# A change to a kernel

A Trainium2 kernel in Tile for eight cores. Each change is traced through the code before it is run; then its result is given, and at the end why.

## The inputs

From the reference program:

~~~python
D_MODEL = 1024
BATCH = 1
SEQ = 2048
DEPTH = 1
N_META = 16
D_MIX = D_MODEL
CONV_WIDTH = D_MIX // 4
HG_WIDTH = D_MIX // 2
HG_HEAD_DIM = 128
HG_HEADS = HG_WIDTH // HG_HEAD_DIM
POOL_WIDTH = D_MIX - CONV_WIDTH - HG_WIDTH
POOL_WINDOWS = (2, 4, 8, 16)
POOL_GROUPS = len(POOL_WINDOWS)
POOL_GROUP_DIM = POOL_WIDTH // POOL_GROUPS
SHORT_CONV_K = 3
FFN_CONV_K = 3
D_FF = 2816
CHUNK = 64
D_IN = 3 * CONV_WIDTH + 4 * HG_WIDTH + POOL_WIDTH
ALPHA = (2 * DEPTH) ** 0.25
BETA = (8 * DEPTH) ** -0.25
LN_EPS = 1e-5
RMS_EPS = 1e-6
F_FLOOR = 1e-30
SPLIT_SIZES = (CONV_WIDTH,) * 3 + (HG_WIDTH,) * 4 + (POOL_WIDTH,)
SPLIT_IDX = tuple(int(s) for s in np.cumsum(SPLIT_SIZES)[:-1])
kernel_name = "hymba_conv_hgrn2_pool_deepnorm"
_first_inputs = setup_float32
_narrow_inputs = setup_float32
~~~

The reference program's inputs, by name, type and shape, before any split over the cores:

~~~text
x: bfloat16 [1, 2048, 1024]
meta_tokens: bfloat16 [16, 1024]
hg_lower_bounds: bfloat16 [1, 512]
w_in: bfloat16 [1, 1024, 3072]
w_conv: bfloat16 [1, 256, 3]
w_pool: bfloat16 [1, 4, 64, 64]
pool_scale: bfloat16 [1, 256]
hg_norm_g: bfloat16 [1, 128]
w_o: bfloat16 [1, 1024, 1024]
ln1_g: bfloat16 [1, 1024]
ln1_b: bfloat16 [1, 1024]
w_up: bfloat16 [1, 1024, 5632]
w_ffn_conv: bfloat16 [1, 5632, 3]
b_ffn_conv: bfloat16 [1, 5632]
w_down: bfloat16 [1, 2816, 1024]
ln2_g: bfloat16 [1, 1024]
ln2_b: bfloat16 [1, 1024]
~~~

## The kernel

This version passes the check below. Parts that the changes do not touch are left out, as marked.

~~~python
import numpy as np
import ml_dtypes
import concourse.bass as bass
import concourse.tile as tile
from concourse import mybir
from concourse.libnrt import PhysicalAddress, get_dma_mask_from_physical, logical_to_physical_core_id
F32 = mybir.dt.float32
BF = mybir.dt.bfloat16
U8 = mybir.dt.uint8
ALU = mybir.AluOpType
ACTF = mybir.ActivationFunctionType
P = 128
HALO = 18
NT = 274
NY = 258
ALPHA = 2.0 ** 0.25
LN_EPS = 1e-5
RMS_EPS = 1e-6
F_FLOOR = 1e-30
WCOLS = 80
def input_shard_spec():
    return {}
def _core_table():
    t = np.zeros((8, P, WCOLS), np.float32)
    for c in range(8):
        for j in range(8):
            t[c, :, 16 + j] = 1.0 if j < c else 0.0
            t[c, :, 24 + j] = 0.0 if j < c else 1.0
        t[c, :64, 68] = 1.0 / 2
        t[c, 64:, 68] = 1.0 / 4
        t[c, :64, 69] = 1.0 / 8
        t[c, 64:, 69] = 1.0 / 15 if c == 0 else 1.0 / 16
        t[c, :64, 70] = 1.0 / 2
        t[c, 64:, 70] = 1.0 / 4
# ... lines 35 to 41 left out
def _masks():
    s = np.arange(P)[:, None]
    t = np.arange(P)[None, :]
    ms = [(s // 4 == t // 4) & (s <= t), (s // 16 == t // 16) & (s // 4 < t // 4), (s // 64 == t // 64) & (s // 16 < t // 16)]
    m = np.stack(ms, 1).astype(np.uint8)
    return np.repeat(m[:, :, None, :], 4, axis=2)
def _early_table():
    t = np.zeros((8, P, 34), np.float32)
    for c in range(8):
        if c:
            t[c, :HALO, :HALO] = np.eye(HALO)
            t[c, :, 18:34] = 8192.0
        else:
            t[c, HALO:HALO + 16, 2:18] = np.eye(16)
            t[c, :, 18:20] = 8192.0
    return t.astype(ml_dtypes.bfloat16)
def _rev(ap):
    dims = [list(d) for d in ap.ap]
    st, n = dims[-1]
    dims[-1] = [-st, n]
    return bass.AP(tensor=ap.tensor, offset=ap.offset + st * (n - 1), ap=dims)
def _address(logical, arm):
    return PhysicalAddress.from_phys(logical_to_physical_core_id(logical, arm.node_id_4), node_id=arm.node_id_4)
def _mask(src, dst, arm):
    return get_dma_mask_from_physical(logical_to_physical_core_id(src, arm.node_id_4), logical_to_physical_core_id(dst, arm.node_id_4))
def kernel(tc, ins, outs):
    nc = tc.nc
    out = outs[0]
    PSUM = bass.MemoryType.PSUM
    with (
        nc.allow_low_precision("bf16 compute"),
        tc.tile_pool(name="cst", bufs=1) as cst,
        tc.tile_pool(name="big", bufs=1) as big,
        tc.tile_pool(name="work", bufs=2) as work,
        tc.tile_pool(name="psum", bufs=8, space=PSUM) as psum,
    ):
        def ps(name):
            return psum.tile([P, 512], F32, tag="ps", name=name)
# ... lines 80 to 85 left out
        OFF_B, OFF_C, OFF_D = 49152, 98304, 114688
        x2 = ins["x"][0]
        ct = cst.tile([P, WCOLS], F32, name="ct")
        identt = cst.tile([P, P], BF, name="identt")
        onest = cst.tile([P, P], BF, name="onest")
        meant = cst.tile([P, P], BF, name="meant")
        aidentt = cst.tile([P, P], BF, name="aidentt")
        ident, ones, mean, aident = identt[:], onest[:], meant[:], aidentt[:]
        early = cst.tile([P, 34], BF, name="early")
        dg, hbig = early[0:HALO + 16, 0:18], early[:, 18:34]
        warm = cst.tile([P, P], BF, name="warm")
        nc.vector.memset(warm[:], 1.0)
        msk = cst.tile([P, 3, 512], U8, name="msk")
        xm = [big.tile([P, 1024], BF, offset=OFF_D + 2048 * i, name=f"xm{i}") for i in range(2)]
        xh = big.tile([HALO + 16, 1024], BF, offset=OFF_D + 4096, name="xh")
# ... lines 101 to 103 left out
        W = {}
        off = 0
        for nm, (c0, n) in cols.items():
            W[nm] = big.tile([P, 8, n], BF, offset=off, name=f"win_{nm}")
            off += 16 * n
        vecs = cst.tile([P, P], BF, name="vecs")
        fct = cst.tile([P, 384], BF, name="fct")
        nc.gpsimd.memset(vecs[:], 0.0)
        nc.gpsimd.memset(fct[:], 0.0)
        def load_w(nm, k0=0, k1=8, eng=nc.sync):
            c0, n = cols[nm]
            eng.dma_start(W[nm][:, k0:k1, :], w_in[:, k0:k1, c0:c0 + n])
        nc.gpsimd.dma_start(xh[HALO:HALO + 16, :], ins["meta_tokens"][:, :])
        nc.scalar.dma_start(identt[:], ident_d[:])
# ... lines 118 to 142 left out
        wpb = cst.tile([P, 2, P], BF, name="wpb")
# ... lines 144 to 149 left out
        nc.vector.memset(meant[:], 1.0 / 1024)
        nc.gpsimd.tensor_scalar(aident, ident, ALPHA, None, ALU.mult)
        zero = cst.tile([P, 1], F32, name="zero")
        nc.vector.memset(zero[:], 0.0)
        mhalf = cst.tile([P, 1], F32, name="mhalf")
        nc.vector.memset(mhalf[:], -0.5)
        epsr = cst.tile([P, 2], F32, name="epsr")
        nc.vector.memset(epsr[:, 0:1], RMS_EPS)
        nc.vector.memset(epsr[:, 1:2], LN_EPS)
        def region(start, end):
            at = [start]
            def alloc(name, shape, dtype):
                n = int(np.prod(shape[1:])) * mybir.dt.size(dtype)
                t = big.tile(shape, dtype, offset=at[0], name=name)
                at[0] += (n + 63) // 64 * 64
                assert at[0] <= end, (name, at[0] - end)
                return t
            return alloc
        E = mybir.EngineType
# ... lines 169 to 171 left out
        NB = 288
        fg = bt("fg", [P, 4, NB], F32)
        R = bt("R", [P, 4, 272], F32)
# ... lines 175 to 177 left out
        KB = [[dt(f"K{i}", [P, 4, NB], BF) for i in range(4)]]
# ... lines 179 to 206 left out
        def table_set(name, after):
            t = nc.scalar.preload_act_table_set(name)
            for a in after:
                tc.add_manual_dep(t.ins, a.ins.name, nosync, reason="table set follows the last user of the one before")
            return t
        def behind(inst, t):
            tc.add_manual_dep(inst.ins, t.ins.name, nosync, reason="uses the table set")
            return inst
        tw = ps("warm")
        def warmup(n):
            for _ in range(n):
                nc.tensor.matmul(tw[:].rearrange("p (a b) -> p a b", a=4), warm[:], warm[:].unsqueeze(1).to_broadcast([P, 4, P]), start=True, stop=True)
        xT = cst.tile([P, 8, NT], BF, name="xT")
        def xm_tr(T):
            c0 = HALO + T * P
            for k0, n in ((0, 2), (2, 2), (4, 4)):
                pt = psum.tile([P, n, P], BF, tag="ps", name="pt")
                for k in range(n):
                    nc.tensor.transpose(pt[:, k, :], xm[T][:, (k0 + k) * P:(k0 + k + 1) * P], ident)
                (nc.vector.tensor_copy if k0 < 4 else nc.scalar.copy)(xT[:, k0:k0 + n, c0:c0 + P], pt[:])
        nc.scalar.preload_act_table_set("sigmoid_and_others")
        with tc.manual_schedule(engines={E.PE}):
# ... lines 229 to 232 left out
            for k in range(8):
                nc.tensor.matmul(phv[:, k, :], xh[:, k * P:(k + 1) * P], dg, start=True, stop=True)
            nc.vector.tensor_copy(xT[:, :, 0:HALO], phv)
            xm_tr(1)
            warmup(1)
        A = [late("A0", [P, 4, NT], BF), late("A1", [P, 4, P + HALO], BF), late("A2", [P, 4, 32], BF)]
        for a in A:
            nc.gpsimd.memset(a[:], 0.0)
        def inproj(w, m, c0=0):
            t = ps("pin")
            for k in range(8):
                nc.tensor.matmul(t[:, c0:NT], W[w][:, k, m * P:(m + 1) * P], xT[:, k, c0:NT], start=(k == 0), stop=(k == 7))
            return t
# ... lines 246 to 248 left out
        for k0, k1 in ((0, 1), (1, 2), (2, 4), (4, 6), (6, 8)):
            for h in range(4):
                for k in range(k0, k1):
                    nc.tensor.matmul(tf[h][:, 0:NT], W["f"][:, k, h * P:(h + 1) * P], xT[:, k, :], start=(k == 0), stop=(k == 7))
                    if k == 0:
                        nc.tensor.matmul(tf[h][:, 0:16], ones, hbig, start=False, stop=False, skip_group_check=True)
        for h in range(4):
            sigs.append(nc.scalar.activation(fg[:, h, 0:NT], tf[h][:, 0:NT], ACTF.Sigmoid))
            sigs.append(nc.scalar.activation(K0[:, h, 0:NT], tf[h][:, 0:NT], ACTF.Sigmoid, scale=-1.0))
            nc.vector.tensor_scalar(fg[:, h, 0:NT], fg[:, h, 0:NT], F_FLOOR, None, ALU.max)
            nc.vector.tensor_tensor_scan(_rev(R[:, h, 0:271]), _rev(fg[:, h, 1:272]), zero[:].to_broadcast([P, 271]), 1.0, ALU.mult, ALU.add)
            nc.vector.tensor_mul(kd[:, h, 0:272], K0[:, h, 0:272], R[:, h, :])
# ... lines 261 to 271 left out
        def itok_mm(c):
            t = ps("pi")
            for k in range(8):
                nc.tensor.matmul(t[:], xT[:, k, 128 * c:128 * c + 128], W["i"][:, k, :], start=(k == 0), stop=(k == 7))
            nc.scalar.copy(itok[c][:], t[:])
        def kd_tr(c):
            t = psum.tile([P, 4, P], BF, tag="ps", name="ptk")
            for h in range(4):
                nc.tensor.transpose(t[:, h, :], kd[:, h, C0[c]:C0[c] + 128], ident)
            nc.scalar.copy(kdT[c][:], t[:])
# ... lines 282 to 284 left out
        ti = psum.tile([P, 4, P], BF, tag="ps", name="ti")
# ... lines 286 to 299 left out
        def ksteps(lev, u, nblk, dec):
            for j in (1, 2, 3):
                s = KB[lev][j - 1]
                d = KB[lev][j]
                if u < 16:
                    sv = s[:].rearrange("p h (n b) -> p (h n) b", b=4 * u)
                    dv = d[:].rearrange("p h (n b) -> p (h n) b", b=4 * u)
                    D_ = dec[:, :, j:j + 1].to_broadcast([P, nblk, j * u])
                    nc.vector.tensor_mul(dv[:, :, 0:j * u], sv[:, :, 0:j * u], D_)
                    nc.scalar.copy(dv[:, :, j * u:j * u + u], KB[lev][0][:].rearrange("p h (n b) -> p (h n) b", b=4 * u)[:, :, j * u:j * u + u])
                else:
                    sv = s[:, :, 0:256].rearrange("p h (n b) -> p h n b", b=4 * u)
                    dv = d[:, :, 0:256].rearrange("p h (n b) -> p h n b", b=4 * u)
                    D_ = dec[:, :, :, j:j + 1].to_broadcast([P, 4, 4, j * u])
                    nc.vector.tensor_mul(dv[:, :, :, 0:j * u], sv[:, :, :, 0:j * u], D_)
        def kcopy(lev, u, j):
            dv = KB[lev][j][:, :, 0:256].rearrange("p h (n b) -> p h n b", b=4 * u)
            sv = KB[lev][0][:, :, 0:256].rearrange("p h (n b) -> p h n b", b=4 * u)
            nc.gpsimd.tensor_copy(dv[:, :, :, j * u:j * u + u], sv[:, :, :, j * u:j * u + u])
# ... lines 319 to 332 left out
        def evac(lev, c, t, b, t0):
            n = 128 if c < 2 else 32
            r = slice(128 - n, 128)
            def v(x):
                x = x[:, :, 0:n]
                return x[:, :, t0:n] if b >= n else x.rearrange("p h (m b) -> p h m b", b=b)[:, :, :, t0:b]
            m = msk[r, lev, :].rearrange("p (h t) -> p h t", h=4)[:, :, 128 - n:128]
            t = t[r, 0:4 * n].rearrange("p (h t) -> p h t", h=4)
            nc.vector.copy_predicated(v(A[c][r]), v(m), v(t))
        vt = cst.tile([P, 4, 64], F32, name="vt")
        gs = late("gs", [P, 4, NY], BF)
        silus = []
        def gate(h):
            t = inproj("g", h, 16)
            silus.append(behind(nc.scalar.activation(gs[:, h, :], t[:, 16:NT], ACTF.Silu), t_silu))
        def block4(c):
            n, k0 = (128 if c < 2 else 32), C0[c]
            t0 = k0 + 128 - n
            t = ps("pA")
            for h in range(4):
                for j in range(4):
                    nc.tensor.matmul(t[:, h * n + j:(h + 1) * n:4], KB[0][j][:, h, k0:k0 + 128], Q[:, h, t0 + j:t0 + n:4], start=True, stop=True)
            evac(0, c, t, 128, 0)
        with tc.manual_schedule(engines={E.PE}):
# ... lines 357 to 369 left out
        def later(inst):
            tc.add_manual_dep(inst.ins, trig.ins.name, mybir.DependencyInfo(mybir.DependencyClass.Sync, mybir.DependencyReason.DATA), reason="weights queue behind the exchange")
        wo = big.tile([P, 8, 1024], BF, offset=OFF_C, name="wo")
        later(nc.sync.dma_start(wo[:], ins["w_o"][0].rearrange("(k p) n -> p k n", p=P)))
        w_up = ins["w_up"][0].rearrange("(k p) (g n) -> p k g n", p=P, g=2)
        WU = {}
        def load_up(c, o):
            WU[c] = big.tile([P, 8, 2, 256], BF, offset=o, name=f"wup{c}")
            for g in range(2):
                later(nc.sync.dma_start(WU[c][:, :, g, :], w_up[:, :, g, 256 * c:256 * c + 256]))
        for c in range(4):
            load_up(c, OFF_B + 8192 * c)
        l2g = cst.tile([P, 512], BF, name="l2g")
        l2b = cst.tile([P, 512], BF, name="l2b")
# ... lines 384 to 386 left out
        avg = cst.tile([P, 3, P], F32, name="avg")
        later(nc.sync.dma_start(avg[:], avg_d[:]))
        l2gq = cst.tile([P, 256], BF, name="l2gq")
        l2bq = cst.tile([P, 256], BF, name="l2bq")
# ... lines 391 to 393 left out
        with tc.manual_schedule(engines={E.PE}):
            block4(1)
            block4(2)
            pv_ = psum.tile([P, 4, P], BF, tag="ps", name="pv_")
# ... lines 398 to 404 left out
        def fcw(jj, tp):
            return vt[:, 1 + tp, jj:jj + 1]
        def wcv(m, tp):
            return vt[:, 1 + tp, 44 + m:45 + m]
# ... lines 409 to 413 left out
        yT = big.tile([P, 8, NY], BF, offset=0, name="yT")
        QC = dt("QC", [P, 4, HALO], BF)
        QF = dt("QF", [P, 4, 256], BF)
        QCF = dt("QCF", [P, 4, HALO], BF)
# ... lines 418 to 428 left out
        with tc.manual_schedule(engines={E.PE, E.DVE, E.Pool, E.Activation}):
            for c in range(3):
                n, k0 = (128 if c < 2 else 32), C0[c]
                t0 = k0 + 128 - n
                t = ps("pA")
                for h in range(4):
                    for j in (1, 2, 3):
                        o_ = t[:, h * n:(h + 1) * n].rearrange("p (m b) -> p m b", b=16)[:, :, 4 * j:4 * j + 4]
                        r_ = Q4[:, h, t0:t0 + n].rearrange("p (m b) -> p m b", b=16)[:, :, 4 * j:4 * j + 4]
                        nc.tensor.matmul(o_, KB[1][j - 1][:, h, k0:k0 + 128], r_, start=True, stop=True)
                evac(1, c, t, 16, 4)
            for j in (1, 2, 3):
# ... lines 441 to 470 left out
            nc.vector.tensor_mul(wgt[:], wgt[:], mk)
            def diag(eng, h, j):
                w_ = wgt[:, h, j:j + 1]
                if eng == 0:
                    nc.vector.tensor_scalar(dgm[:, min(h, 2), j, :], ident, w_, None, ALU.mult)
                elif eng == 1:
                    nc.scalar.mul(dgm[:, min(h, 2), j, :], ident, w_)
                else:
                    nc.gpsimd.tensor_scalar(dgm[:, min(h, 2), j, :], ident, w_, None, ALU.mult)
            pvs = []
            def pool_in(m):
                t = inproj("p", m)
                v = bt2(f"pv{m}", [P, NT], F32)
                nc.scalar.copy(v[:], t[:, 0:NT])
                pvs.append(v)
# ... lines 486 to 491 left out
            for h in range(4):
                nc.tensor.matmul(t[:, h * 32 + 16:h * 32 + 32], KB[2][0][:, h, 160:288], Q16[:, h, 272:288], start=True, stop=True)
            evac(2, 2, t, 128, 16)
            for c in range(2):
                c0 = 128 * c
                t = ps("pA")
                for h in range(4):
                    for j in (1, 2, 3):
                        o_ = t[:, h * 128:(h + 1) * 128].rearrange("p (m b) -> p m b", b=64)[:, :, 16 * j:16 * j + 16]
                        r_ = Q16[:, h, c0:c0 + 128].rearrange("p (m b) -> p m b", b=64)[:, :, 16 * j:16 * j + 16]
                        nc.tensor.matmul(o_, KB[2][j - 1][:, h, c0:c0 + 128], r_, start=True, stop=True)
                evac(2, c, t, 64, 16)
            t = ps("pAx")
            tv = t[:].rearrange("p (c h t) -> p c h t", c=2, h=4)
            for c in range(2):
                for h in range(4):
                    nc.tensor.matmul(tv[:, c, h, :], K64[:, h, 128 * c:128 * c + 128], Q64[:, h, 128 * c + 64:128 * c + 128], start=True, stop=True)
            tx = tv
            t = ps("pAB")
            tab = t[:].rearrange("p (h t) -> p h t", h=4)
            for h in range(4):
                nc.tensor.matmul(tab[:, h, :], K128[:, h, 0:128], Q128[:, h, 128:256], start=True, stop=True)
            t = ps("pAC")
            tv = t[:, 0:8 * HALO].rearrange("p (c h t) -> p c h t", c=2, h=4)
            for h in range(4):
                nc.tensor.matmul(tv[:, 0, h, :], K128[:, h, 0:128], QC[:, h, :], start=True, stop=True)
                nc.tensor.matmul(tv[:, 1, h, :], K128[:, h, 128:256], Q64[:, h, 256:NT], start=True, stop=True)
            pool_in(1)
            nc.scalar.copy(A[0][:, :, 128:256], tab)
            nc.scalar.copy(A[0][:, :, 256:NT], tv[:, 0])
            nc.scalar.copy(A[1][:, :, 128:146], tv[:, 1])
            for c in range(2):
                nc.scalar.copy(A[c][0:64, :, 64:128], tx[0:64, c])
            fins = []
            for m in range(2):
                v = pvs[m]
                s = work.tile([P, NT], F32, name="pl_s", tag="w", bufs=10)
                s2 = bt2("pl_s2", [P, NT], F32) if m == 0 else work.tile([P, NT], F32, name="pl_s2", tag="w", bufs=10)
                nc.gpsimd.tensor_add(s[:, 1:NT], v[:, 1:NT], v[:, 0:NT - 1])
                if m == 0:
                    nc.gpsimd.tensor_add(s2[64:128, 3:NT], s[64:128, 3:NT], s[64:128, 1:NT - 2])
                    nc.gpsimd.tensor_copy(s2[0:64, 3:NT], s[0:64, 3:NT])
                    fins.append(s2)
                else:
                    nc.gpsimd.tensor_add(s2[:, 3:NT], s[:, 3:NT], s[:, 1:NT - 2])
                    s8 = work.tile([P, NT], F32, name="pl_s8", tag="w", bufs=10)
                    nc.gpsimd.tensor_add(s8[:, 7:NT], s2[:, 7:NT], s2[:, 3:NT - 4])
                    s16 = bt2("pl_s16", [P, NT], F32)
                    nc.gpsimd.tensor_add(s16[64:128, 16:NT], s8[64:128, 16:NT], s8[64:128, 8:NT - 8])
                    nc.gpsimd.tensor_copy(s16[0:64, 16:NT], s8[0:64, 16:NT])
                    fins.append(s16)
            def conv_a(m):
                tcc = inproj("c", 2 + m, 14)
                cc_s = work.tile([P, NT], F32, name="cc_s", tag="w", bufs=10)
                nc.scalar.copy(cc_s[:, 14:NT], tcc[:, 14:NT])
                return cc_s
            def conv_b(m, cc_s):
                tcv = inproj("c", 4 + m, 14)
                pr = work.tile([P, NT], F32, name="pr", tag="w", bufs=10)
                nc.vector.tensor_mul(pr[:, 14:NT], cc_s[:, 14:NT], tcv[:, 14:NT])
                cv = work.tile([P, NY], F32, name="cv", tag="w", bufs=10)
                nc.scalar.mul(cv[:], pr[:, 16:NT], wcv(m, 2))
                return pr, cv
            def conv_c(m, tp, pr, cv):
                nc.vector.scalar_tensor_tensor(cv[:], pr[:, 14 + tp:NT - 2 + tp], wcv(m, tp), cv[:], ALU.mult, ALU.add)
            def conv_d(m, cv):
                tcb = inproj("c", m, 16)
                nc.vector.tensor_mul(yT[:, m, :], cv[:], tcb[:, 16:NT])
            cc0 = conv_a(0)
            cc1 = conv_a(1)
            for h, j in ((1, 5), (1, 6), (3, 4), (3, 5), (3, 6)):
                diag(1, h, j)
            pd = [work.tile([P, NY], BF, name="pl_d", tag="wb", bufs=5) for m in range(2)]
            def pool_d(m):
                fin, v, d = fins[m], pvs[m], pd[m]
                nc.vector.scalar_tensor_tensor(d[:], fin[:, 16:NT], ct[:, 70 + m:71 + m], v[:, 16:NT], ALU.mult, ALU.subtract)
            def pool_e(m):
                fin, v, d = fins[m], pvs[m], pd[m]
                nc.vector.scalar_tensor_tensor(d[:, 0:1], fin[:, 16:17], ct[:, 68 + m:69 + m], v[:, 16:17], ALU.mult, ALU.subtract)
            acc = bt2("acc", [P, P], F32)
            def acc_step(j):
                sj, wj = srecv[:, j, 256:384], wgt[:, 2, j:j + 1]
                if j == 0:
                    nc.vector.tensor_scalar(acc[:], sj, wj, None, ALU.mult)
                else:
                    nc.vector.scalar_tensor_tensor(acc[:] if j < 6 else Sin[:, 256:384], sj, wj, acc[:], ALU.mult, ALU.add)
            acc_step(0)
            pool_d(0)
            acc_step(1)
            pool_e(0)
            for j in (2, 3, 4):
                acc_step(j)
            x0 = conv_b(0, cc0)
            acc_step(5)
            x1_ = conv_b(1, cc1)
            acc_step(6)
            conv_c(0, 1, *x0)
            def pool_m(m):
                t2 = ps("ppool")
                nc.tensor.matmul(t2[:, 0:NY], wpb[:, m, :], pd[m][:], start=True, stop=True)
                nc.scalar.mul(yT[:, 6 + m, :], t2[:, 0:NY], psc[:, m:m + 1])
            for hs, follow in (((0, 1), lambda: (pool_m(0), pool_d(1))), ((3,), lambda: (pool_e(1), conv_c(0, 0, *x0), conv_c(1, 1, *x1_), conv_c(1, 0, *x1_)))):
                t = ps("pSin")
                h0 = min(hs)
                for h in hs:
                    for j in range(7):
                        nc.tensor.matmul(t[:, 128 * (h - h0):128 * (h - h0) + 128], dgm[:, min(h, 2), j, :], srecv[:, j, 128 * h:128 * h + 128], start=(j == 0), stop=(j == 6))
                nc.vector.tensor_copy(Sin[:, 128 * h0:128 * h0 + 128 * len(hs)], t[:, 0:128 * len(hs)])
                follow()
            to = [ps(f"po{h}") for h in range(4)]
            for h in range(4):
                t = to[h]
                hs = slice(128 * h, 128 * h + 128)
                nc.tensor.matmul(t[:, 16:NT], itok[0][:, hs], A[0][:, h, 16:NT], start=True, stop=False, skip_group_check=True)
                nc.tensor.matmul(t[:, 128:NT], itok[1][:, hs], A[1][:, h, :], start=False, stop=False, skip_group_check=True)
                nc.tensor.matmul(t[:, 256:NT], itok[2][:, hs], A[2][:, h, 0:HALO], start=False, stop=False, skip_group_check=True)
            for h in range(4):
                t = to[h]
                hs = slice(128 * h, 128 * h + 128)
                nc.tensor.matmul(t[:, 16:256], Sin[:, hs], QF[:, h, 16:256], start=False, stop=False, skip_group_check=True)
                nc.tensor.matmul(t[:, 256:NT], Sin[:, hs], QCF[:, h, :], start=False, stop=True, skip_group_check=True)
            pool_m(1)
        with tc.manual_schedule(engines={E.PE, E.DVE, E.Activation}):
            lnx = []
            og = [bt2(f"og{h}", [P, NY], F32) for h in range(4)]
            def rms_a(h):
                t = to[h]
                sq = work.tile([P, NY], BF, name="sq", tag="wb", bufs=5)
                nc.scalar.activation(sq[:], t[:, 16:NT], ACTF.Square)
                nc.vector.tensor_mul(og[h][:], t[:, 16:NT], gs[:, h, :])
                return sq
            def rms_b(hs, sqs):
                rl = [work.tile([P, NY], F32, name="rl", tag="w", bufs=10) for h in hs]
                for h, r in zip(hs, rl):
                    t2 = ps("pss")
                    nc.tensor.matmul(t2[:, 0:NY], ones, sqs[h][:], start=True, stop=True)
                    behind(nc.scalar.activation(r[:], t2[:, 0:NY], ACTF.Ln, bias=epsr[:, 0:1], scale=1.0 / 128), t_ln)
                for r in rl:
                    lnx.append(behind(nc.scalar.activation(r[:], r[:], ACTF.Exp, scale=-0.5), t_ln))
                return rl
            def rms_c(h, rl):
                nc.vector.scalar_tensor_tensor(yT[:, 2 + h, :], og[h][:], gno, rl[:], ALU.mult, ALU.mult)
            sqs = [rms_a(h) for h in range(4)]
            conv_d(0, x0[1])
            rls = rms_b((0, 1), sqs)
            conv_d(1, x1_[1])
            rls += rms_b((2, 3), sqs)
            for h in range(4):
                rms_c(h, rls[h])
        for c in (4, 5):
            load_up(c, OFF_B + 8192 * c)
        for c in range(6, 11):
            load_up(c, 8192 * (c - 5))
        HW = NY // 2
        ln = region(OFF_D + 8192, OFF_D + 45056)
        z = ln("z", [P, 8, NY], BF)
        zsq = ln("zsq", [P, 8, NY], BF)
        x1 = big.tile([P, 8, NY], BF, offset=OFF_D + 56320, name="x1")
        KO = (6, 7, 0, 1, 2, 3, 4, 5)
        GRP = ((0, 1, 2), (3, 4, 5), (6, 7))
        tmq = [None, None]
        def zsum(t, H, fs):
            n, f0, f1 = len(fs), fs[0], fs[-1] + 1
            cs = slice(H * HW, H * HW + HW)
            nc.vector.scalar_tensor_tensor(z[:, f0:f1, cs], xT[:, f0:f1, 16 + H * HW:16 + H * HW + HW], ALPHA,
                                           t[:, 0:HW * n].rearrange("p (f t) -> p f t", t=HW), ALU.mult, ALU.add)
            nc.scalar.activation(zsq[:, f0:f1, cs], z[:, f0:f1, cs], ACTF.Square)
        def mix_mm(t, H, i_, f, ks):
            for k in ks:
                nc.tensor.matmul(t[:, i_ * HW:i_ * HW + HW], wo[:, k, f * P:(f + 1) * P], yT[:, k, H * HW:H * HW + HW], start=(k == KO[0]), stop=(k == KO[7]))
        def stats(H, g):
            cs = slice(H * HW, H * HW + HW)
            if g == 0:
                t = ps("pst")
                tmq[H] = (t[:, 0:HW], t[:, 256:256 + HW])
            tm, tq = tmq[H]
            for f in GRP[g]:
                nc.tensor.matmul(tm, mean, z[:, f, cs], start=(f == 0), stop=(f == 7), skip_group_check=True)
                nc.tensor.matmul(tq, mean, zsq[:, f, cs], start=False, stop=(f == 7), skip_group_check=True)
        ZP = [[ln(f"zp{v}{i}", [P, HW], BF) for i in range(3)] for v in range(2)]
        MS = ln("ms", [P, HW], F32)
        def pair(v, i, eng):
            a = (z, zsq)[v]
            eng.tensor_add(ZP[v][i][:], a[:, 2 * i, 0:HW], a[:, 2 * i + 1, 0:HW])
        def stats0(i):
            if i == 0:
                t = ps("pst")
                tmq[0] = (t[:, 0:HW], t[:, 256:256 + HW])
            a, b = (ZP[0][i][:], ZP[1][i][:]) if i < 3 else (z[:, i + 3, 0:HW], zsq[:, i + 3, 0:HW])
            nc.tensor.matmul(tmq[0][0], mean, a, start=(i == 0), stop=(i == 4), skip_group_check=True)
            nc.tensor.matmul(tmq[0][1], mean, b, start=False, stop=(i == 4), skip_group_check=True)
        ND = [[ln(f"zn{H}{g}", [P, 2, HW], F32) for g in range(4)] for H in range(2)]
        RS = [ln(f"rs{H}", [P, HW], F32) for H in range(2)]
        M2 = [ln(f"m2{H}", [P, HW], F32) for H in range(2)]
        def rstd(H):
            tm, tq = tmq[H]
            rs, m2 = RS[H], M2[H]
            nc.scalar.activation(m2[:], tm, ACTF.Square)
            if H == 0:
                nc.scalar.copy(MS[:], tm)
            nc.vector.tensor_sub(rs[:], tq, m2[:])
            nc.vector.tensor_scalar(rs[:], rs[:], 0.0, None, ALU.max)
            behind(nc.scalar.activation(rs[:], rs[:], ACTF.Ln, bias=epsr[:, 1:2]), t_ln)
            lnx.append(behind(nc.scalar.activation(rs[:], rs[:], ACTF.Exp, scale=-0.5), t_ln))
        def center(H, g):
            nc.vector.tensor_sub(ND[H][g][:], z[:, 2 * g:2 * g + 2, H * HW:H * HW + HW], tmq[H][0].unsqueeze(1).to_broadcast([P, 2, HW]))
        def scale(H, g):
            zn, cs = ND[H][g], slice(H * HW, H * HW + HW)
            nc.vector.tensor_mul(zn[:], zn[:], RS[H][:].unsqueeze(1).to_broadcast([P, 2, HW]))
            f = 2 * g
            nc.scalar.activation(x1[:, f, cs], zn[:, 0, :], ACTF.Identity, bias=l1b[:, f:f + 1], scale=l1g[:, f:f + 1])
            nc.gpsimd.tensor_scalar(x1[:, f + 1, cs], zn[:, 1, :], l1g[:, f + 1:f + 2], l1b[:, f + 1:f + 2], ALU.mult, ALU.add)
        WD = [big.tile([P, 11, 1024], BF, offset=OFF_D + 22528 * i, name=f"wdn{i}") for i in range(2)]
        w_dn = ins["w_down"][0].rearrange("(j p) n -> p j n", p=P)
        act = big.tile([P, 22, 256], BF, offset=OFF_D + 45056, name="act")
        def up_mm(t, j, g, c0, n, ks=range(8)):
            wt = WU[j // 2]
            o = (j % 2) * P
            for k in ks:
                nc.tensor.matmul(t[:, c0:c0 + n], wt[:, k, g, o:o + P], x1[:, k, c0:c0 + n], start=(k == 0), stop=(k == 7))
        pre = {}
        NPRE = 3
        def up_pre(H, ks, banks):
            for b in banks:
                up_mm(pre[b], b[0], b[1], H * HW, HW, ks)
        with tc.manual_schedule(engines={E.PE, E.DVE, E.Activation, E.Pool}):
            tg = [ps("pmix") for f in range(6)]
            for ks in (KO[0:3], KO[3:6]):
                for f in range(6):
                    mix_mm(tg[f], 0, 0, f, ks)
            for f in range(6):
                mix_mm(tg[f], 0, 0, f, KO[6:8])
                zsum(tg[f], 0, (f,))
                if f in (1, 3):
                    pair(0, f // 2, nc.gpsimd)
                    pair(1, f // 2, nc.gpsimd)
            pair(0, 2, nc.vector)
            t = ps("pmix")
            for i_, f in enumerate(GRP[2]):
                mix_mm(t, 0, i_, f, KO)
            zsum(t, 0, GRP[2])
            pair(1, 2, nc.vector)
            t10 = ps("pmix")
            mix_mm(t10, 1, 0, 0, KO)
            stats0(0)
            stats0(1)
            mix_mm(t10, 1, 1, 1, KO[0:4])
            stats0(2)
            stats0(3)
            stats0(4)
            mix_mm(t10, 1, 1, 1, KO[4:8])
            mix_mm(t10, 1, 2, 2, KO)
            rstd(0)
            for g in (2, 3):
                nc.gpsimd.tensor_sub(ND[0][g][:], z[:, 2 * g:2 * g + 2, 0:HW], MS[:].unsqueeze(1).to_broadcast([P, 2, HW]))
            center(0, 0)
            zsum(t10, 1, GRP[0])
            center(0, 1)
            t11 = ps("pmix")
            for i_, f in enumerate(GRP[1]):
                mix_mm(t11, 1, i_, f, KO)
            t12 = ps("pmix")
            for i_, f in enumerate(GRP[2]):
                mix_mm(t12, 1, i_, f, KO)
            stats(1, 0)
            scale(0, 0)
            scale(0, 1)
            zsum(t11, 1, GRP[1])
            zsum(t12, 1, GRP[2])
            scale(0, 2)
            scale(0, 3)
            banks = [(j, g) for j in range(NPRE) for g in range(2)] + [(NPRE, 0)]
            for b in banks:
                pre[b] = ps("pup")
            up_pre(0, (0, 1, 2, 3), banks[0:3])
            stats(1, 1)
            stats(1, 2)
            rstd(1)
            up_pre(0, (0, 1, 2, 3), banks[3:5])
            up_pre(0, (4, 5), banks[0:5])
            up_pre(0, range(6), banks[5:])
            up_pre(0, (6, 7), banks)
            center(1, 0)
            center(1, 1)
            scale(1, 0)
            center(1, 2)
            scale(1, 1)
            center(1, 3)
            scale(1, 2)
            scale(1, 3)
            t_silu2 = table_set("silu_and_others", lnx)
            for k in (0, 2, 4, 6):
                up_pre(1, (k, k + 1), banks)
        PIECES = tuple((32 * q, 32) for q in range(8))
        NQ = len(PIECES)
        NX = NQ - 1
        SPLIT = (0, 14, 14, 14, 14, 14, 14, 12)
        obl = cst.tile([P, 256], BF, name="obl")
        xr, xc, off = [], [], 0
        for t0, n in PIECES[:NX]:
            xr.append(big.tile([P, 8 * n // P, P], BF, offset=off, name=f"xr{len(xr)}"))
            xc.append(big.tile([P, 8 * n // P, P // n, n], BF, offset=OFF_C + off, name=f"xc{len(xc)}"))
            off += 16 * n
        assert off <= 8192
        def tokens_first(q):
            t0, n = PIECES[q]
            nc.gpsimd.tensor_copy(xc[q][:], x1[:, :, 2 + t0:2 + t0 + n].rearrange("p (h f) t -> p f h t", h=P // n))
            nc.sync.dma_start_transpose(xr[q][:], xc[q][:].rearrange("p f h t -> p (f h t)"))
        for i in range(2):
            nc.sync.dma_start(WD[i][:], w_dn[:, 11 * i:11 * i + 11, :])
        silus2 = []
        def glu(j, u):
            sl = work.tile([P, 256], F32, name="sl", tag="w", bufs=10)
            silus2.append(behind(nc.scalar.activation(sl[:], u[0][:], ACTF.Silu), t_silu2))
            (nc.gpsimd if j < 20 else nc.vector).tensor_mul(act[:, j, :], sl[:], u[1][:])
        with tc.manual_schedule(engines={E.DVE, E.Activation}):
            before = None
            for j in range(22):
                tt = []
                for g in range(2):
                    if (j, g) in pre:
                        tt.append(pre[j, g])
                    else:
                        tt.append(ps("pup"))
                        up_mm(tt[g], j, g, 0, NY)
                u = []
                for g in range(2):
                    jj = 22 * g + j
                    a = work.tile([P, 256], F32, name=f"u{g}", tag="w", bufs=10)
                    nc.scalar.activation(a[:], tt[g][:, 2:NY], ACTF.Identity, bias=fcb[:, jj:jj + 1], scale=fcw(jj, 2))
                    nc.vector.scalar_tensor_tensor(a[:], tt[g][:, 1:NY - 1], fcw(jj, 1), a[:], ALU.mult, ALU.add)
                    nc.vector.scalar_tensor_tensor(a[:], tt[g][:, 0:256], fcw(jj, 0), a[:], ALU.mult, ALU.add)
                    u.append(a)
                if before:
                    glu(*before)
                if 3 <= j < 3 + NX:
                    tokens_first(j - 3)
                before = (j, u)
            glu(*before)
            rt = cst.tile([P, 2], F32, name="rt")
            nc.scalar.activation(rt[:, 0:1], epsr[:, 1:2], ACTF.Abs_reciprocal_sqrt)
        gat, off = [], OFF_B
        for q, (t0, n) in enumerate(PIECES):
            gat.append(big.tile([P, 8, 8 * n], BF, offset=off, name=f"gat{q}"))
            off += 128 * n
        mvs = [cst.tile([P, 11], F32, name=f"mv{q}") for q in range(NQ)]
        for mv in mvs:
            nc.gpsimd.memset(mv[:], 1.0)
            nc.gpsimd.memset(mv[:, 2:3], LN_EPS)
        def down(t, q, js):
            t0, n = PIECES[q]
            w = 8 * n
            ts = slice(t0, t0 + n)
            for j in js:
                for h in range(P // n):
                    nc.tensor.matmul(t[n * h:n * h + n, 0:w], act[:, j, ts], WD[j // 11][:, j % 11, w * h:w * h + w],
                                     start=(j == 0), stop=(j == 21), tile_position=(0, n * h))
                if j == 19 and q >= NX:
                    for f in range(w // P):
                        for h in range(P // n):
                            nc.tensor.matmul(t[n * h:n * h + n, f * P:(f + 1) * P], x1[:, h * w // P + f, 2 + t0:2 + t0 + n], aident,
                                             start=False, stop=False, tile_position=(0, n * h))
        def ln2_a(q, t):
            st = work.tile([P, 6], F32, name="st")
            nc.vector.bn_stats(st[:], t[:, 0:8 * PIECES[q][1]])
            mv = mvs[q]
            nc.vector.bn_aggr(mv[:, 0:2], st[:])
            m, c = P // PIECES[q][1] - 1, 72 if PIECES[q][1] == 64 else 73
            nc.vector.tensor_scalar(bass.AP(tensor=mv.tensor, offset=mv[:, 3:4].offset, ap=[list(mv[:, 3:4].ap[0]), [m + 2, 2], [1, m]]),
                                    ct[:, c:c + m].unsqueeze(1).to_broadcast([P, 2, m]), mv[:, 0:1], None, ALU.mult)
            return mv
        lst = cst.tile([P, 12], F32, name="lst")
        eps2 = cst.tile([P, 2], F32, name="eps2")
        nc.gpsimd.memset(eps2[:, 0:1], 0.0)
        nc.gpsimd.memset(eps2[:, 1:2], 2 * LN_EPS)
        def ln2_last(t):
            th = ps("ph2")
            for h in range(4):
                o = slice(32 * h, 32 * h + 32)
                nc.tensor.matmul(th[o, 0:2], avg[:, 1, o], eps2[:], start=True, stop=False, tile_position=(0, 32 * h))
            nc.vector.bn_stats(lst[:, 0:6], t[:, 0:256])
            nc.vector.tensor_tensor(lst[:, 7:11:3], lst[:, 1:5:3], lst[:, 1:5:3], ALU.mult)
            for i, (a, w) in enumerate(((2, 2), (5, 2), (1, 1), (4, 1))):
                for h in range(4):
                    o = slice(32 * h, 32 * h + 32)
                    src, c = (lst[:, a:a + 1], 1) if w == 2 else (lst[:, a:a + 7:6], 0)
                    nc.tensor.matmul(th[o, c:2], avg[:, w, o], src, start=False, stop=i == 3, tile_position=(0, 32 * h))
            r2 = work.tile([P, 20], F32, name="r2")
            nc.vector.tensor_scalar(r2[:, 17:18], th[:, 0:1], th[:, 0:1], th[:, 1:2], ALU.mult, ALU.subtract)
            nc.vector.tensor_scalar(r2[:, 18:19], r2[:, 17:18], -1.0, LN_EPS, ALU.mult, ALU.max)
            nc.scalar.activation(r2[:, 19:20], r2[:, 18:19], ACTF.Abs_reciprocal_sqrt)
            y = work.tile([P, 256], F32, name="y32")
            nc.vector.scalar_tensor_tensor(y[:], t[:, 0:256], th[:, 0:1], l2gq[:], ALU.subtract, ALU.mult)
            return y, r2
        def ln2_b(q, t, mv):
            n = PIECES[q][1]
            w = 8 * n
            th = ps("ph2")
            np_ = P // n
            for h in range(np_):
                o = slice(n * h, n * h + n)
                nc.tensor.matmul(th[o, 0:2 * np_ + 3], avg[:, 0, o], mv[:, 0:2 * np_ + 3], start=True, stop=True, tile_position=(0, n * h))
            r2 = work.tile([P, 20], F32, name="r2")
            nc.vector.tensor_copy(r2[:, 0:2 * np_ + 3], th[:, 0:2 * np_ + 3])
            nc.vector.scalar_tensor_tensor(r2[:, 11:12 + np_], r2[:, 1:np_ + 2], 1.0, r2[:, np_ + 2:2 * np_ + 3], ALU.mult, ALU.mult, accum_out=r2[:, 18:19])
            nc.gpsimd.tensor_tensor(r2[:, 19:20], r2[:, 18:19], mhalf[:], ALU.pow)
            y = work.tile([P, w], F32, name=f"y{n}")
            nc.vector.scalar_tensor_tensor(y[:], t[:, 0:w], r2[:, 0:1], (l2g if n == 64 else l2gq)[:], ALU.subtract, ALU.mult)
            return y, r2
        def ln2_c(q, y, r2):
            ob = gat[q][:, 0] if q < NQ - 1 else obl[:]
            if q < NQ - 2:
                nc.scalar.mul(y[:], y[:], r2[:, 19:20])
                nc.gpsimd.tensor_add(ob, y[:], (l2b if PIECES[q][1] == 64 else l2bq)[:])
                return ob
            nc.vector.scalar_tensor_tensor(ob, y[:], r2[:, 19:20], (l2b if PIECES[q][1] == 64 else l2bq)[:], ALU.mult, ALU.add)
            return ob
        with tc.collective(replica_groups=[list(range(8))], shared_outs=[g_[:] for g_ in gat], sems=NQ) as cc:
            def send(q, ob):
                for arm in tc.SwitchCoreId([E.Pool], n=256):
                    rank, first = arm.logical % 8, arm.logical - arm.logical % 8
                    if rank:
                        cc.remote_dma(gat[q][:, rank], ob, remote_sem=cc.sems[q], pid=_address(first, arm).pnc,
                                      routing_id=_address(first, arm).rid, dma_engine_mask=_mask(first + rank, first, arm))
                    elif q == 0:
                        cc.wait_entry_barrier(synchronizes=[])
                    elif q == NQ - 1:
                        nc.gpsimd.dma_start(rows(q)[:, :, 0], obl[:])
            def rows(q):
                t0, n = PIECES[q]
                return out[0].rearrange("(r t) (h f) -> h t r f", r=8, f=8 * n)[:, t0:t0 + n]
            def store(qs):
                for arm in tc.SwitchCoreId([E.Pool, E.SP, E.Activation] if NQ - 1 in qs else [E.Pool, E.SP], n=256):
                    first = arm.logical - arm.logical % 8
                    if arm.logical == first:
                        for q in qs:
                            n = PIECES[q][1]
                            r0 = 1 if q == NQ - 1 else 0
                            cc.wait_inc(cc.sems[q], sum(bin(_mask(first + r, first, arm)).count("1") for r in range(1, 8)), acquire=[gat[q][:]])
                            for h in range(P // n):
                                (nc.sync if q < NQ - 2 else (nc.sync, nc.scalar, nc.sync, nc.gpsimd if q == NQ - 1 else nc.scalar)[h]).dma_start(rows(q)[h][:, r0:8], gat[q][n * h:n * h + n, r0:8])
            with tc.manual_schedule(engines={E.PE, E.DVE}):
                prev = None
                for q in range(NQ):
                    t = ps('pd')
                    down(t, q, range(SPLIT[q]))
                    if prev:
# ... lines 939 to 943 left out
                    if q < NX:
                        w = 8 * PIECES[q][1]
                        tz = big.tile([P, w], F32, offset=OFF_C + 8192 + 2048 * (q % 2), name=f"tz{q}")
                        nc.vector.scalar_tensor_tensor(tz[:], xr[q][:].rearrange("p f t -> p (f t)"), ALPHA, t[:, 0:w], ALU.mult, ALU.add)
                        t = tz
                    prev = (t, ln2_a(q, t)) if q < NQ - 1 else None
                yr = ln2_last(t)
                send(NQ - 1, ln2_c(NQ - 1, *yr))
            store((NQ - 2, NQ - 1))
~~~

## The check

Each version is built for the chip and then run in the instruction-level simulator with its race detector on. The run must end, and the outputs must be finite and agree with the reference within bounds. A version can fail by a data race, a semaphore race, a deadlock, NaN or inf, wrong values, a read of memory that it has not written, or a refusal by the build. The simulator fills memory that was never written with NaN and refuses most reads of bytes that still belong to an earlier tile. Tile gives a tile its slot at its first write; tiles of one tag take their slots in the order in which the code first writes them, while other ready work may be reordered; a deadlock over slots is found when the kernel is built.

## Change 1, to the kernel above

~~~diff
--- before.py
+++ after.py
@@ -659,27 +659,23 @@
         def mix_mm(t, H, i_, f, ks):
             for k in ks:
                 nc.tensor.matmul(t[:, i_ * HW:i_ * HW + HW], wo[:, k, f * P:(f + 1) * P], yT[:, k, H * HW:H * HW + HW], start=(k == KO[0]), stop=(k == KO[7]))
-        def stats(H, g):
+        ZP = [[ln(f"zp{v}{i}", [P, HW], BF) for i in range(6)] for v in range(2)]
+        MS = ln("ms", [P, HW], F32)
+        PAIRS = ((0, 0), (0, 2), (0, 4), (1, 0), (1, 3), (1, 6))
+        def pair(v, i, eng):
+            a, (H, f) = (z, zsq)[v], PAIRS[i]
             cs = slice(H * HW, H * HW + HW)
-            if g == 0:
-                t = ps("pst")
-                tmq[H] = (t[:, 0:HW], t[:, 256:256 + HW])
-            tm, tq = tmq[H]
-            for f in GRP[g]:
-                nc.tensor.matmul(tm, mean, z[:, f, cs], start=(f == 0), stop=(f == 7), skip_group_check=True)
-                nc.tensor.matmul(tq, mean, zsq[:, f, cs], start=False, stop=(f == 7), skip_group_check=True)
-        ZP = [[ln(f"zp{v}{i}", [P, HW], BF) for i in range(3)] for v in range(2)]
-        MS = ln("ms", [P, HW], F32)
-        def pair(v, i, eng):
-            a = (z, zsq)[v]
-            eng.tensor_add(ZP[v][i][:], a[:, 2 * i, 0:HW], a[:, 2 * i + 1, 0:HW])
-        def stats0(i):
-            if i == 0:
-                t = ps("pst")
-                tmq[0] = (t[:, 0:HW], t[:, 256:256 + HW])
-            a, b = (ZP[0][i][:], ZP[1][i][:]) if i < 3 else (z[:, i + 3, 0:HW], zsq[:, i + 3, 0:HW])
-            nc.tensor.matmul(tmq[0][0], mean, a, start=(i == 0), stop=(i == 4), skip_group_check=True)
-            nc.tensor.matmul(tmq[0][1], mean, b, start=False, stop=(i == 4), skip_group_check=True)
+            eng.tensor_add(ZP[v][i][:], a[:, f, cs], a[:, f + 1, cs])
+        def stats(H, *terms):
+            cs = slice(H * HW, H * HW + HW)
+            for w, i in terms:
+                a, b = (ZP[0][i][:], ZP[1][i][:]) if w == "p" else (z[:, i, cs], zsq[:, i, cs])
+                first, last = tmq[H] is None, (w, i) == (("f", 7), ("p", 5))[H]
+                if first:
+                    t = ps("pst")
+                    tmq[H] = (t[:, 0:HW], t[:, 256:256 + HW])
+                nc.tensor.matmul(tmq[H][0], mean, a, start=first, stop=last, skip_group_check=True)
+                nc.tensor.matmul(tmq[H][1], mean, b, start=False, stop=last, skip_group_check=True)
         ND = [[ln(f"zn{H}{g}", [P, 2, HW], F32) for g in range(4)] for H in range(2)]
         RS = [ln(f"rs{H}", [P, HW], F32) for H in range(2)]
         M2 = [ln(f"m2{H}", [P, HW], F32) for H in range(2)]
@@ -733,12 +729,9 @@
             pair(1, 2, nc.vector)
             t10 = ps("pmix")
             mix_mm(t10, 1, 0, 0, KO)
-            stats0(0)
-            stats0(1)
+            stats(0, ("p", 0), ("p", 1))
             mix_mm(t10, 1, 1, 1, KO[0:4])
-            stats0(2)
-            stats0(3)
-            stats0(4)
+            stats(0, ("p", 2), ("f", 6), ("f", 7))
             mix_mm(t10, 1, 1, 1, KO[4:8])
             mix_mm(t10, 1, 2, 2, KO)
             rstd(0)
@@ -753,19 +746,24 @@
             t12 = ps("pmix")
             for i_, f in enumerate(GRP[2]):
                 mix_mm(t12, 1, i_, f, KO)
-            stats(1, 0)
+            stats(1, ("p", 3), ("f", 2))
+            pair(0, 3, nc.gpsimd)
             scale(0, 0)
             scale(0, 1)
+            pair(1, 3, nc.vector)
             zsum(t11, 1, GRP[1])
+            pair(0, 4, nc.gpsimd)
             zsum(t12, 1, GRP[2])
+            pair(1, 4, nc.gpsimd)
+            pair(0, 5, nc.vector)
             scale(0, 2)
+            pair(1, 5, nc.vector)
             scale(0, 3)
             banks = [(j, g) for j in range(NPRE) for g in range(2)] + [(NPRE, 0)]
             for b in banks:
                 pre[b] = ps("pup")
             up_pre(0, (0, 1, 2, 3), banks[0:3])
-            stats(1, 1)
-            stats(1, 2)
+            stats(1, ("p", 4), ("f", 5), ("p", 5))
             rstd(1)
             up_pre(0, (0, 1, 2, 3), banks[3:5])
             up_pre(0, (4, 5), banks[0:5])
~~~

### Trace

1. The diff, in order.
   - Hunk 1 replaces `stats(H, g)`, `pair` and `stats0` with a table `PAIRS` and one `stats(H, *terms)`. `ZP` grows from 2×3 to 2×6 tiles of [128, 129] bf16 in the `ln` region. The bank `pst` and the list `tmq` are kept.
   - Hunk 2 rewrites the five `stats0` calls as two `stats(0, ...)` calls on PE.
   - Hunk 3 turns `stats(1, 0)` into `stats(1, ("p", 3), ("f", 2))` and adds six `pair` calls on Pool and DVE for indices 3, 4 and 5. It also replaces `stats(1, 1)` and `stats(1, 2)` with `stats(1, ("p", 4), ("f", 5), ("p", 5))`.
   - No explicit semaphore, pool tag or DMA changes.

2. Space in the region. `ln = region(OFF_D + 8192, OFF_D + 45056)` has 36864 bytes. Then `z` and `zsq` are 4128 bytes each, rounded to 4160, so 8320. `ZP` is 12 tiles of 258 bytes rounded to 320, so 3840. `MS` is 576. `ND` is 8 × 1088 = 8704. `RS` and `M2` are 4 × 576 = 2304. The sum is 23744, so the assert in `alloc` holds, and successive offsets keep these tiles apart.

3. Do the indices of the new `pair` match the old ones for H = 0? `PAIRS[0..2]` is (0, 0), (0, 2), (0, 4). The old slice was `a[:, 2 * i, 0:HW]` plus `2 * i + 1`, which gives features 0+1, 2+3, 4+5 over columns 0:129. The new `cs` is 0:129 for H = 0, so the calls `pair(0, f // 2, nc.gpsimd)` and the DVE ones for index 2 do the same work.

4. First trip of `stats(0, ("p", 0), ("p", 1))`. `tmq[0]` is None, so `first` is True, `ps("pst")` is taken, and the matmul into columns 0:129 has `start=True`. The second, into 256:385, has `start=False`. The Trainium skill's PSUM page states that a `first_mm` matmul clears the written bits of the whole 2 KiB bank, and a later one without it overwrites where the bit is clear. So the second sum begins fresh. The next term finds `tmq[0]` set and accumulates. The last, `("f", 7)`, equals `("f", 7)`, so `stop=True`. Features covered are 0+1, 2+3, 4+5, 6, 7. The operands have all been written: index 2 by `pair(0, 2, nc.vector)` and `pair(1, 2, nc.vector)`, features 6 and 7 by `zsum(t, 0, GRP[2])`. The half H = 0 holds.

5. Flags and coverage for H = 1. The terms are p3 (features 0+1), f2, p4 (3+4), f5, p5 (6+7). That is all eight, once each. `first` falls on p3 and `last` on `("p", 5)`. With `mean` at 1/1024 the arithmetic would be right, provided each pair tile holds its sum when it is read.

6. Who writes `ZP[0][3]` and `ZP[1][3]` before p3 reads them? The code, in its order, is:
   `stats(1, ("p", 3), ("f", 2))`
   `pair(0, 3, nc.gpsimd)`
   `scale(0, 0)`
   `scale(0, 1)`
   `pair(1, 3, nc.vector)`
   The first line emits `nc.tensor.matmul(tmq[1][0], mean, ZP[0][3][:], start=True, ...)` and then one with `ZP[1][3][:]` for `tmq[1][1]`. The only writers of those two tiles are the two `pair` calls after it.

7. Could an earlier call have filled them? Before this point the calls to `pair` in the block are `pair(0, f // 2, ...)` and `pair(1, f // 2, ...)` with f = 1 and 3, so indices 0 and 1, then `pair(0, 2, ...)` and `pair(1, 2, ...)`. Index 3 is never passed. `ZP` is a new allocation from `ln`, and no memset touches it.

8. Could scheduling put the adds ahead of the matmul? The block is `tc.manual_schedule(engines={E.PE, E.DVE, E.Activation, E.Pool})`, so each of the engines concerned keeps its written order. Dependences come from the access history in traced order. When the matmul is traced there is no previous write of `ZP[0][3]`, so no read-after-write edge to the Pool add is formed. When the add is traced it finds an earlier reader, and the edge that results makes the add wait for the matmul. The dependence is therefore the reverse of the one needed, and it is firm: the matmul comes first on every schedule.

9. What bytes does the matmul then meet? The tile has had no first write, so it owns no bytes through one. Its offset comes after 8320 bytes for `z` and `zsq` and 6 to 12 slots of 320 for `ZP`, within `OFF_D + 8192` onwards. What earlier tile used those bytes is not certain, since the definitions of `bt`, `dt` and `late` are partly left out. Either the bytes hold an earlier tile's data or nothing was written there; in both cases the matmul reads memory that is not its tile's. `z` for H = 1, feature 0 to 2, is by contrast ready through `zsum(t10, 1, GRP[0])`, so the `("f", 2)` term is sound.

10. The other new pairs. `pair(0, 4)` follows `zsum(t11, 1, GRP[1])`, which writes features 3 to 5 of H = 1 in `z` and, by ScalarE, in `zsq`; `pair(1, 4)` comes later still. `pair(0, 5)` and `pair(1, 5)` follow `zsum(t12, 1, GRP[2])`, features 6 and 7. Their reader is the second `stats(1, ...)`, after all four. The operands are bf16 in SBUF, so Pool is permitted. These are ordered by the tracked reads and writes, and show no fault.

11. Does a cycle of waits arise? The matmul waits only on `mean`, the bank and no add; the adds wait on the matmul. There is no loop in those edges. A builder that will not place an unwritten tile might stop earlier, which the printed lines do not settle.

12. Weighing. The only fault found is the term `("p", 3)` placed ahead of both of its producers. It occurs on every schedule, before any wrong statistic could be compared and before any output. If the read were let through, NaN or stale sums would spread into `rstd(1)`, but the refused read comes first. The forecast is a read of memory not written under that tile; a refusal or stall at build is the lesser possibility.

Verdict before the run: it reads memory that it has not written, or goes out of bounds (chance of passing: 3 in 100).

### Result

The version read memory that it had not written, or went out of bounds.

~~~text
concourse.bass_interp.WorkerFailure: Worker process crashed during simulation: 2 (exit code 1), 3 (exit code 1), 5 (exit code 1), 6 (exit code 1), 7 (exit code 1), 8 (exit code 1)
Worker 2 raised RuntimeError: Attempt to read data for sbuf tensor zp03_1057 (id: 128) accessed memory that's potentially conflicting with
- K4_1_183 (line 163, id: 38)
(The other workers' errors are in this exception's `raised`, and on stderr.)
~~~

## Trying a fix

Steps 6 to 9 found this fault. The message's `zp03` is `ZP[0][3]`, read by `stats(1, ("p", 3), ("f", 2))` before its first write, and `K4_1` is the earlier tile on those bytes, which step 9 left open. `ZP[1][3]` has the same slip.

~~~diff
--- before.py
+++ after.py
@@ -747,9 +747,9 @@
             for i_, f in enumerate(GRP[2]):
                 mix_mm(t12, 1, i_, f, KO)
+            pair(0, 3, nc.gpsimd)
+            pair(1, 3, nc.vector)
             stats(1, ("p", 3), ("f", 2))
-            pair(0, 3, nc.gpsimd)
             scale(0, 0)
             scale(0, 1)
-            pair(1, 3, nc.vector)
             zsum(t11, 1, GRP[1])
             pair(0, 4, nc.gpsimd)
~~~

Both adds now precede their reader and follow `zsum(t10, 1, GRP[0])`, which writes features 0 to 2 of `z` and `zsq` for H = 1. They take over the bytes once the earlier tiles are done. Pairs 4 and 5 already precede the second `stats(1, ...)`. Banks and region total stay the same. The remaining risks are bf16 rounding of the pair sums, already used for H = 0, and a hidden wait cycle, which the printed order does not show. Chance of passing: 92 in 100.

The patched version passed the check.

The pass confirms that with both adds above `stats(1, ("p", 3), ("f", 2))` the refused read is gone; it was not run on a chip. The patch cures the fault and keeps every pair sum and every term of the change. It gives up only the DVE order of the change: `pair(1, 3, nc.vector)` now stands ahead of `scale(0, 0)` and `scale(0, 1)`. Directly after `zsum(t10, 1, GRP[0])` would be another place for both adds.

## Why change 1 failed

The check refuses most reads of bytes that still belong to an earlier tile, this matmul's among them, and a tile gets its slot only at its first write. Before the change, `stats(1, 0)` read `z` and `zsq` directly, and `zsum(t10, 1, GRP[0])` above it had written them.

A chip would be harmed too, by the code's own order: the matmul would multiply leftover bytes into `tmq[1]`, and features 0 and 1 of the second half would be missing from mean and variance.

The trace in hindsight. Steps 6 to 8 decided it, and the patched version's pass bears them out. The result settles step 9's doubt about the bytes, which belonged to an earlier tile, and step 11's, since the builder let the unwritten tile through to the simulator.

Step 9 is false in "6 to 12 slots of 320": `ZP[0][3]` is the fourth tile allocated and `ZP[1][3]` the tenth, so 3 and 9 slots precede them. Its other open part, which earlier tile owned the bytes, rested on left-out lines. Step 2 recounts correctly to 23744 of 36864 bytes.

To carry over. When a change replaces direct operands by precomputed partial sums, check for each new term, index by index, that the writes which make the values it reads stand above the matmul in the code.
